# A change to a kernel

A Trainium2 kernel in raw Bass. Each change is traced through the code before it is run; then its result is given, and at the end why.

## The inputs

From the reference program:

~~~python
D_MODEL = 2048
BATCH = 1
SEQ = 256
DEPTH = 1
HEAD_DIM = 128
N_ATT_HEADS = 8
N_KV_GROUPS = 2
HEADS_PER_GROUP = N_ATT_HEADS // N_KV_GROUPS
ATT_WIDTH = N_ATT_HEADS * HEAD_DIM
KV_WIDTH = N_KV_GROUPS * HEAD_DIM
N_CONV_GROUPS = 8
CONV_WIDTH = N_CONV_GROUPS * HEAD_DIM
MIX_WIDTH = ATT_WIDTH + CONV_WIDTH
N_MIX_GROUPS = N_ATT_HEADS + N_CONV_GROUPS
N_BRANCH = 3
CMP_BLOCK = 32
CMP_STRIDE = 16
CMP_HIDDEN = 512
SLC_BLOCK = 64
N_SELECT = 16
WINDOW = 512
Q_BLOCK = 128
CONV_K = 3
PEER_HEADS = 8
N_KEYS = 128
N_EXPERTS = N_KEYS * N_KEYS
PEER_QDIM = 256
PEER_HALF = PEER_QDIM // 2
PEER_TOPK = 16
TOKEN_CHUNK = 128
ALPHA = (2.0 * DEPTH) ** 0.25
BETA = (8.0 * DEPTH) ** -0.25
LN_EPS = 1e-5
RMS_EPS = 1e-6
NEG_INF = -1e30
FORCE_BONUS = 1e4
SPLIT_SIZES = (ATT_WIDTH, KV_WIDTH, KV_WIDTH, KV_WIDTH, KV_WIDTH, KV_WIDTH, KV_WIDTH,
               N_ATT_HEADS * N_BRANCH, CONV_WIDTH, CONV_WIDTH, CONV_WIDTH)
IN_WIDTH = sum(SPLIT_SIZES)
def setup_inputs(seed: int = 0) -> dict:
    key = jax.random.key(seed)
    ks = jax.random.split(key, 24)
    L, D = DEPTH, D_MODEL
    nrm = lambda k, shape, sc: jax.random.normal(k, shape, jnp.float32) * sc
    col_scale = np.concatenate([
        np.ones(ATT_WIDTH), np.ones(KV_WIDTH), np.full(KV_WIDTH, BETA), np.ones(KV_WIDTH),
        np.full(KV_WIDTH, BETA), np.ones(KV_WIDTH), np.full(KV_WIDTH, BETA),
        np.ones(N_ATT_HEADS * N_BRANCH), np.full(CONV_WIDTH, BETA), np.ones(CONV_WIDTH),
        np.ones(CONV_WIDTH)]).astype(np.float32)
    return {
        'x': nrm(ks[0], (BATCH, SEQ, D), 1.0),
        'w_in': nrm(ks[1], (L, D, IN_WIDTH), D ** -0.5) * jnp.asarray(col_scale),
        'cmp_k_pos': nrm(ks[2], (L, CMP_BLOCK, HEAD_DIM), 0.1),
        'cmp_k_w1': nrm(ks[3], (L, CMP_BLOCK * HEAD_DIM, CMP_HIDDEN), (CMP_BLOCK * HEAD_DIM) ** -0.5),
        'cmp_k_b1': nrm(ks[4], (L, CMP_HIDDEN), 0.01),
        'cmp_k_w2': nrm(ks[5], (L, CMP_HIDDEN, HEAD_DIM), CMP_HIDDEN ** -0.5),
        'cmp_v_pos': nrm(ks[6], (L, CMP_BLOCK, HEAD_DIM), 0.1),
        'cmp_v_w1': nrm(ks[7], (L, CMP_BLOCK * HEAD_DIM, CMP_HIDDEN), (CMP_BLOCK * HEAD_DIM) ** -0.5),
        'cmp_v_b1': nrm(ks[8], (L, CMP_HIDDEN), 0.01),
        'cmp_v_w2': nrm(ks[9], (L, CMP_HIDDEN, HEAD_DIM), CMP_HIDDEN ** -0.5),
        'conv_w': nrm(ks[10], (L, CONV_K, CONV_WIDTH), 0.5),
        'head_norm_g': 1.0 + nrm(ks[11], (L, MIX_WIDTH), 0.02),
        'w_out': nrm(ks[12], (L, MIX_WIDTH, D), BETA * MIX_WIDTH ** -0.5),
        'ln1_g': 1.0 + nrm(ks[13], (L, D), 0.02),
        'ln1_b': nrm(ks[14], (L, D), 0.01),
        'w_query': nrm(ks[15], (L, D, PEER_HEADS * PEER_QDIM), D ** -0.5),
        'sub_keys': nrm(ks[16], (L, PEER_HEADS, 2, N_KEYS, PEER_HALF), PEER_HALF ** -0.5),
        'expert_u': nrm(ks[17], (L, N_EXPERTS, D), D ** -0.5),
        'expert_v': nrm(ks[18], (L, N_EXPERTS, D), BETA),
        'ln2_g': 1.0 + nrm(ks[19], (L, D), 0.02),
        'ln2_b': nrm(ks[20], (L, D), 0.01),
    }
def setup_inputs(seed=0):
    import zlib
    import numpy as np
    out = dict(_drawn_inputs(seed))
    spreads = {}
    factors = {'cmp_k_pos': 3.051, 'cmp_k_b1': 31.207, 'cmp_v_b1': 2.96, 'ln2_g': 8.508, 'ln2_b': 16.746}
    for name, (base, spread) in spreads.items():
        noise = np.random.default_rng([zlib.crc32(name.encode()), seed]).standard_normal(out[name].shape)
        drawn = base * np.exp(spread * noise) if base else spread * noise
        out[name] = __import__('jax').numpy.asarray(drawn.astype(out[name].dtype))
    for name, factor in factors.items():
        out[name] = (out[name] * factor).astype(out[name].dtype)
    return out
~~~

## The kernel

This version passes the check below. Parts that the changes do not touch are left out, as marked.

~~~python
import concourse.bass as bass
from concourse import mybir
F32 = mybir.dt.float32
F32R = mybir.dt.float32r
BF16 = mybir.dt.bfloat16
U32 = mybir.dt.uint32
ALU = mybir.AluOpType
ACT = mybir.ActivationFunctionType
AX = mybir.AxisListType
P = 128
D = 2048
SEQ = 256
KC = D // P
HD = 128
NH, NG = 8, 2
# ... lines 16 to 23 left out
NCMP = (SEQ - 32) // 16 + 1
CHID = 512
NKEY = 128
TOPK = 16
# ... lines 28 to 33 stand in the diff
LN_EPS = 1e-5
RMS_EPS = 1e-6
MASKED = 1e30
SLOPES = [2.0 ** (-8.0 * (h + 1) / NH) for h in range(NH)]
S_KV = 0
S_CMP = S_KV + 16
S_GRP = S_CMP + 64
GRP_SLOTS = 80
S_OUT = S_GRP + NG * GRP_SLOTS
S_Q = S_OUT + 64
def build(nc, x, w_in, cmp_k_pos, cmp_k_w1, cmp_k_b1, cmp_k_w2, cmp_v_pos, cmp_v_w1, cmp_v_b1, cmp_v_w2,
# ... lines 45 to 49 left out
    wout_v = w_out[0].rearrange("(k p) c -> p k c", p=P)
    wq_v = w_query[0].rearrange("(k p) c -> p k c", p=P)
# ... lines 52 to 54 left out
    def at(name, shape, dt, offset=None):
        n = 2 if dt is BF16 else 4
        for s in shape[1:]:
            n *= s
        if offset is None:
            offset, top[0] = top[0], top[0] + (n + 31) // 32 * 32
        assert offset + n <= nc.sbuf_usable_end, name
        return nc.alloc_sbuf_tensor_at(name, shape, dt, offset=offset)
    K = 1024
    o_act = top[0]
# ... lines 65 to 68 left out
    o_ring = top[0]
    w_ring = at("w_ring", [P, 4, 8, 256], F32, o_ring)
    oc = o_ring + 16 * K
    top[0] = oc + 128 * K
    xh = at("xh", [P, 2, D], F32, oc + 16 * K)
# ... lines 74 to 76 left out
    def tmp(name, shape, dt=F32):
        n = 4
        for s in shape[1:]:
            n *= s
        t = at(name, shape, dt, pos[0])
        pos[0] += (n + 31) // 32 * 32
        assert pos[0] <= oc + 112 * K, name
        return t
# ... lines 85 to 112 left out
    norm_g = tmp("norm_g", [P, 2, 4])
    kc_g = tmp("kc_g", [P, 16])
# ... lines 115 to 126 stand in the diff
    y_sb = tmp("y_sb", [P, 8, SEQ])
    sq = tmp("sq", [P, 8, SEQ])
# ... lines 129 to 134 left out
    hidT = at("hidT", [P, 2, 4, 32], F32, oc + 44 * K)
    w2 = at("w2", [P, 2, 4, HD], F32, oc + 46 * K)
# ... lines 137 to 147 stand in the diff
        n = 4
        for s in shape[1:]:
# ... lines 150 to 168 left out
    u_dot = at("u_dot", [P, NU, TOPK], F32, oc + 99 * K)
    u_act = at("u_act", [P, NU, TOPK], F32, oc + 100 * K)
    gate = at("gate", [P, NU, TOPK], F32, oc + 101 * K)
    n_max = at("n_max", [P, NU], F32, oc + 102 * K)
    g_sum = at("g_sum", [P, NU], F32, oc + 102 * K + 64)
    g_inv = at("g_inv", [P, NU], F32, oc + 102 * K + 128)
    l2st = at("l2st", [P, 2, 4, 6], F32, oc + 102 * K + 192)
# ... lines 176 to 189 stand in the diff
        tr_done tr_hi tr_lo params_T params_ok gw_hi_ok gw_ready gate_mm gate_sig gate_ok
        blk_raw blk_hi_ok blk_ready hid_mm hid_ready hidT_mm hidT_ok cmp_mm cmp_ok
# ... lines 192 to 198 stand in the diff
    s_w = [nc.alloc_semaphore(f"s_w{i}") for i in range(4)]
    s_x = [nc.alloc_semaphore(f"s_x{i}") for i in range(4)]
    s_w1 = [nc.alloc_semaphore(f"s_w1_{i}") for i in range(4)]
    s_u = [nc.alloc_semaphore(f"s_u{i}") for i in range(RU)]
    s_v = [nc.alloc_semaphore(f"s_v{i}") for i in range(RV)]
    def bview(i, *shape):
        n = 1
        for s in shape:
            n *= s
        names_ = "abc"[:len(shape)]
        if len(shape) == 1:
# ... lines 210 to 215 stand in the diff
    def _(sp):
        def load_w(c, src, after):
            if after is not None:
                sp.wait_ge(S["lo_done"], after)
            for n in range(2):
                sp.dma_start(w_ring[:, c % 4, 4 * n:4 * n + 4, :], src[:, 4 * n:4 * n + 4, :]
                             ).then_inc(s_w[c % 4], 16)
        def load_x(q):
            sp.dma_start(xh[:, :, 512 * q:512 * q + 512], x_v[:, :, 512 * q:512 * q + 512]).then_inc(s_x[q], 16)
        for c in range(4):
# ... lines 226 to 228 left out
            t, hh = divmod(c, 2)
            load_w(c, win_v[:, 8 * hh:8 * hh + 8, KV0 + 256 * t:KV0 + 256 * t + 256], None)
        with sp.Fori(0, NG) as g:
            for t in range(10):
                for hh in range(2):
                    c = 2 * t + hh
                    after = S_GRP + GRP_SLOTS * g + 4 * (c - 3) if c >= 4 else 4 + 4 * c + (S_GRP + GRP_SLOTS - 16) * g
                    if t < 2:
                        sp.wait_ge(S["lo_done"], after)
                        for b in range(2):
                            src = kv_v[t, bass.ds(g, 1), b].rearrange("g p k c -> p k (g c)")
                            sp.dma_start(w_ring[:, c % 4, :, 128 * b:128 * b + 128],
                                         src[:, 8 * hh:8 * hh + 8, :]).then_inc(s_w[c % 4], 16)
# ... lines 242 to 253 stand in the diff
                         ).then_inc(S["s_ln2row"], 16)
        for t in range(2):
            for q in range(4):
                sp.wait_ge(S["final_ok"], 4 * t + q + 1)
                sp.dma_start(out_v[:, t, 512 * q:512 * q + 512], xh[:, t, 512 * q:512 * q + 512]
                             ).then_inc(S["s_out"], 16)
        sp.wait_ge(S["s_out"], 16 * 8)
    @block.gpsimd
    def _(pool):
# ... lines 263 to 294 left out
        for i in range(16):
            if i < 4:
                pool.wait_ge(s_w[i], 32)
            else:
# ... lines 299 to 309 stand in the diff
                pool.wait_ge(S["ids_ok"], n + 1)
            if m >= RU:
                pool.wait_ge(S["dots_done"], m - RU + 1)
            nc.gpsimd.indirect_dma_start(out=u_slot[m % RU][:, :], out_offset=None, in_=expert_u[0],
                                         in_offset=bass.IndirectOffsetOnAxis(ap=eid[:, n, k:k + 1], axis=0)
# ... lines 315 to 331 stand in the diff
        def tile(kind, acc, s, lo=0, hi=8):
            for c in range(lo, hi):
                pe.wait_ge(S["lo_done"], s + c + 1)
                r = c % 4
                for kk in range(2):
                    k = 2 * c + kk
                    for b in range(2):
                        o = bank[acc][:, 256 * b:256 * b + 256]
                        half = slice(128 * b, 128 * b + 128)
                        if kind == "T":
                            w = slice(256 * kk + 128 * b, 256 * kk + 128 * b + 128)
                            pairs = ((w_hi[:, r, w], act_hi[:, k, :]), (w_hi[:, r, w], act_lo[:, k, :]),
                                     (w_lo[:, r, w], act_hi[:, k, :]))
                        else:
                            a_hi, a_lo = (act_hi, act_lo) if kind == "V" else (mix_hi, mix_lo)
                            w = slice(256 * kk, 256 * kk + 256)
                            pairs = ((a_hi[:, k, half], w_hi[:, r, w]), (a_hi[:, k, half], w_lo[:, r, w]),
                                     (a_lo[:, k, half], w_hi[:, r, w]))
                        for n, (st, mv) in enumerate(pairs):
                            ins = nc.tensor.matmul(o, st, mv, start=(k == 0 and b == 0 and n == 0),
                                                   stop=(k == KC - 1 and n == 2), skip_group_check=True)
                ins.then_inc(S["slot_used"], 1)
# ... lines 354 to 361 stand in the diff
                for t in range(2):
                    col = 128 * (2 * u + kk)
                    ins = nc.tensor.transpose(bank[4 + u % 4][:, 256 * kk + 128 * t:256 * kk + 128 * t + 128],
                                              xh[:, t, col:col + 128], ident[:, :])
            ins.then_inc(S["tr_done"], 1)
        def first_tile(n0, s, units):
            for c in range(8):
                for u in range(units[c - 1] if c else 0, units[c]):
                    transpose_unit(n0, u)
                pe.wait_ge(S["tr_lo"], n0 + c + 1)
                tile("T", 0, s, c, c + 1)
# ... lines 373 to 375 left out
        nc.tensor.transpose(bank[2][:, 0:104], prow[0:104, :], ident[0:104, 0:104]).then_inc(S["params_T"], 1)
        tile("T", 1, S_KV + 8)
        pe.wait_ge(S["gw_ready"], 1)
        for t in range(2):
            tk = slice(128 * t, 128 * t + 128)
            for k in range(KC):
# ... lines 382 to 384 left out
                ins = nc.tensor.matmul(o, act_lo[:, k, tk], gw_hi[:, k, :], start=False, stop=(k == KC - 1))
        ins.then_inc(S["gate_mm"], 1)
        pe.wait_ge(S["s_const"], 1)
        pe.wait_ge(S["params_ok"], 1)
        for kv in range(2):
            pe.wait_ge(S["blk_ready"], kv + 1)
            o = bank[(2, 4)[kv]][0:30, :]
            for j in range(32):
                q = 32 * kv + j
                pe.wait_ge(S["lo_done"], S_CMP + q + 1)
                nc.tensor.matmul(o, blk_hi[:, kv, j, :], w_hi[:, q % 4, :], start=(j == 0), stop=False)
                nc.tensor.matmul(o, blk_hi[:, kv, j, :], w_lo[:, q % 4, :], start=False, stop=False)
                nc.tensor.matmul(o, blk_lo[:, kv, j, :], w_hi[:, q % 4, :], start=False, stop=False
                                 ).then_inc(S["slot_used"], 1)
# ... lines 399 to 401 left out
        for kv in range(2):
            for m in range(4):
                o = bank[5][:, 128 * kv + 32 * m:128 * kv + 32 * m + 30]
                ins = nc.tensor.transpose(o, hid[0:30, kv, 128 * m:128 * m + 128], ident[0:30, 0:30])
        ins.then_inc(S["hidT_mm"], 1)
# ... lines 407 to 410 left out
        for g in range(NG):
            for m in range(4):
                ins = nc.tensor.matmul(bank[7][0:NCMP, 128 * g:128 * g + 128], hidT[:, 1, m, 15 * g:15 * g + 15],
                                       w2[:, 1, m, :], start=(m == 0), stop=(m == 3))
        ins.then_inc(S["cmp_mm"], 1)
        pe.wait_ge(S["cmp_ok"], 1)
        pe.wait_ge(S["gate_sig"], 1)
        with pe.Fori(0, NG) as g:
            s = S_GRP + GRP_SLOTS * g
            def score(r):
# ... lines 421 to 426 left out
                for t in range(2):
                    ins = nc.tensor.matmul(bank[3][:, 256 + 16 * t:272 + 16 * t], qT[:, r, 128 * t:128 * t + 128],
                                           kc_g[:, :], start=True, stop=True)
                ins.then_inc(S["qk_done"], 1)
            def transpose_probs(r):
# ... lines 432 to 438 left out
                for t in range(2):
                    ins = nc.tensor.transpose(bank[5][0:16, 256 + 128 * t:384 + 128 * t], scc[:, t, :], ident[:, :])
                ins.then_inc(S["pt_done"], 1)
            def attend(r):
# ... lines 443 to 450 left out
                for t, parts in ((0, parts0), (1, parts1)):
                    for n, (vv, pp) in enumerate(parts):
                        ins = nc.tensor.matmul(bank[6][:, 128 * t:128 * t + 128], vv, pp,
                                               start=(n == 0), stop=(n == len(parts) - 1))
                ins.then_inc(S["o_done"], 1)
            pe.wait_ge(S["acc_dve"], 4 * g + 1)
            tile("T", 0, s)
            pe.wait_ge(S["acc_dve"], 4 * g + 2)
            tile("V", 1, s + 8)
            pe.wait_ge(S["acc_act"], 6 * g + 1)
            tile("T", 0, s + 16)
            pe.wait_ge(S["acc_act"], 6 * g + 2)
            tile("T", 1, s + 24)
            pe.wait_ge(S["acc_act"], 6 * g + 3)
            pe.wait_ge(S["grp_ready"], g + 1)
            score(0)
            tile("T", 0, s + 32)
            transpose_probs(0)
            score(1)
            pe.wait_ge(S["acc_act"], 6 * g + 4)
            tile("T", 1, s + 40)
# ... lines 472 to 474 left out
            pe.wait_ge(S["acc_act"], 6 * g + 5)
            tile("T", 0, s + 48)
# ... lines 477 to 479 left out
            pe.wait_ge(S["acc_dve"], 4 * g + 3)
            tile("T", 1, s + 56)
            attend(2)
            transpose_probs(3)
            pe.wait_ge(S["acc_dve"], 4 * g + 4)
            tile("T", 0, s + 64)
            attend(3)
            pe.wait_ge(S["acc_act"], 6 * g + 6)
            tile("T", 1, s + 72, 0, 4)
            def mean_square(n):
                pe.wait_ge(S["squared"], 4 * g + n + 1)
                nc.tensor.matmul(bank[2 + n][:, :], ones[:, :],
                                 sq[:, 2 * n:2 * n + 2, :].rearrange("p a t -> p (a t)"),
                                 start=True, stop=True).then_inc(S["norm_mm"], 1)
            for n in range(3):
# ... lines 495 to 537 stand in the diff
                if k == 0:
# ... lines 539 to 544 stand in the diff
                                           v_slot[m % RV][:, 512 * q:512 * q + 512],
                                           start=m % (TOPK * PH) == 0, stop=m % (TOPK * PH) == TOPK * PH - 1)
                ins.then_inc(S["v_used"], 1)
    @block.scalar
    def _(act):
# ... lines 550 to 555 left out
            (b1row[0:1, 1, :], cmp_v_b1),
            (gw[:, :, :], win_v[:, :, GATE0:GATE0 + 24]),
# ... lines 558 to 563 stand in the diff
        def hi_w(s, c, n):
            for q in range(c, c + n):
                if q % 4 == 0:
                    act.wait_ge(s_w[(q // 4) % 4], s_count(s, q))
                if not (isinstance(s, int) and s + q < 4):
                    act.wait_ge(S["slot_used"], s + q - 3)
                src = w_ring[:, (q // 4) % 4, 2 * (q % 4):2 * (q % 4) + 2, :].rearrange("p k c -> p (k c)")
                nc.scalar.activation(w_hi[:, q % 4, :], src, ACT.Copy).then_inc(S["hi_done"], 1)
# ... lines 572 to 575 left out
        def transpose_hi(n0, u):
            act.wait_ge(S["tr_done"], n0 + u + 1)
            nc.scalar.activation(act_hi[:, 2 * u:2 * u + 2, :], bview(4 + u % 4, 2, SEQ), ACT.Copy
                                 ).then_inc(S["tr_hi"], 1)
# ... lines 580 to 585 left out
        nc.scalar.activation(gw_hi[:, :, :], gw[:, :, :], ACT.Copy).then_inc(S["gw_hi_ok"], 1)
        hi_w(S_KV, 8, 8)
        for kv in range(2):
            act.wait_ge(S["blk_raw"], kv + 1)
            nc.scalar.activation(blk_hi[:, kv, :, :], blk[:, :, :], ACT.Copy).then_inc(S["blk_hi_ok"], 1)
        def hi_cmp(q0, q1):
            for q in range(q0, q1):
                if q % 4 == 0:
                    act.wait_ge(s_w1[(q // 4) % 4], 16 * (q // 16 + 1))
                act.wait_ge(S["slot_used"], S_CMP + q - 3)
# ... lines 596 to 610 left out
        with act.Fori(0, NG) as g:
            s = S_GRP + GRP_SLOTS * g
            def expo(r, c):
# ... lines 614 to 622 left out
                for t in range(2):
                    ins = nc.scalar.activation(scc[:, t, 0:NCMP], scc[:, t, 0:NCMP], ACT.Exp,
                                               bias=nmx[:, 4 + t:5 + t], accum_out=sums[:, 4 + t:5 + t])
# ... lines 626 to 634 left out
            def tile_out(dst, src, end, scale=1.0):
                act.wait_ge(S["slot_used"], s + end)
                nc.scalar.activation(dst, src, ACT.Copy, scale=scale).then_inc(S["acc_act"], 1)
# ... lines 638 to 678 left out
            def mix_part(k, n0, n1):
                act.wait_ge(S["mixf_ready"], 2 * g + k + 1)
                if n0 == 0:
                    nc.scalar.activation(mix_hi[:, bass.ds(R * g, R), :], y_sb[:, 0:4, :], ACT.Copy)
                    n0 = 2
                w = 2 * (n1 - n0)
                nc.scalar.activation(mix_hi[:, bass.ds(R * g + NH + 2 * n0 - 4, w), :],
                                     y_sb[:, 2 * n0:2 * n1, :], ACT.Copy).then_inc(S["mix_hi_ok"], 1)
# ... lines 687 to 690 left out
            hi_w(s, 76, 3)
            inverse_rms(0, 3)
            hi_w(s, 80, 1)
            mix_part(0, 0, 3)
            hi_w(s, 81, 1)
            act.wait_ge(S["y_conv"], 2 * g + 2)
            square(3)
# ... lines 698 to 745 stand in the diff
                                 accum_out=g_sum[:, n:n + 1]).then_inc(S["exp_ok"], 1)
        def gelu_unit(n):
            act.wait_ge(S["dots_done"], TOPK * (n + 1))
            nc.scalar.activation(u_act[:, n, :], u_dot[:, n, :], ACT.Gelu_apprx_tanh).then_inc(S["gelu_ok"], 1)
# ... lines 750 to 772 stand in the diff
    def _(dve):
        V = nc.vector
        def lo_w(s, c, n):
            for q in range(c, c + n):
                dve.wait_ge(S["hi_done"], s + q + 1)
                src = w_ring[:, (q // 4) % 4, 2 * (q % 4):2 * (q % 4) + 2, :].rearrange("p k c -> p (k c)")
                V.tensor_tensor(w_lo[:, q % 4, :], src, w_hi[:, q % 4, :].bitcast(F32), ALU.subtract
                                ).then_inc(S["lo_done"], 1)
        def transpose_lo(n0, u):
            dve.wait_ge(S["tr_hi"], n0 + u + 1)
            V.tensor_tensor(act_lo[:, 2 * u:2 * u + 2, :], bview(4 + u % 4, 2, SEQ),
                            act_hi[:, 2 * u:2 * u + 2, :].bitcast(F32), ALU.subtract).then_inc(S["tr_lo"], 1)
# ... lines 785 to 790 left out
        V.tensor_copy(params[:, :], bank[2][:, 0:104]).then_inc(S["params_ok"], 1)
# ... lines 792 to 795 left out
        def blocks(kv):
            dve.wait_ge(S["slot_used"], S_KV + 8 * (kv + 1))
            for g in range(NG):
                for hh in range(2):
                    src = bank[kv][:, 256 * g + 16 * hh:256 * g + 16 * hh + 240].rearrange("p (n s) -> p s n", s=16)
                    add = params[:, 40 + 32 * kv + 16 * hh:56 + 32 * kv + 16 * hh].unsqueeze(2).to_broadcast([P, 16, NCMP])
                    V.tensor_tensor(blk[:, 16 * hh:16 * hh + 16, 15 * g:15 * g + 15], src, add, ALU.add)
            dve.drain().then_inc(S["blk_raw"], 1)
            dve.drain().then_inc(S["acc_dve"], 1)
# ... lines 805 to 809 left out
        def lo_cmp(q0, q1):
            for q in range(q0, q1):
                dve.wait_ge(S["hi_done"], S_CMP + q + 1)
                V.tensor_tensor(w_lo[:, q % 4, :], w1_ring[:, (q // 4) % 4, q % 4, :],
                                w_hi[:, q % 4, :].bitcast(F32), ALU.subtract).then_inc(S["lo_done"], 1)
# ... lines 815 to 834 left out
        with dve.Fori(0, NG) as g:
# ... lines 836 to 838 left out
            def bias(r):
# ... lines 840 to 854 left out
            def scale(r):
# ... lines 856 to 935 left out
            def normed(k, n0, n1):
                for n in range(n0, n1):
                    dve.wait_ge(S["rms_ok"], 4 * g + n + 1)
                    for b in range(2 * n, 2 * n + 2):
                        ins = V.scalar_tensor_tensor(y_sb[:, b, :], y_sb[:, b, :], norm_g[:, b // 4, b % 4:b % 4 + 1],
# ... lines 941 to 943 left out
                ins.then_inc(S["mixf_ready"], 1)
            def mix_part(k, n0, n1):
                dve.wait_ge(S["mix_hi_ok"], 2 * g + k + 1)
                if n0 == 0:
                    V.tensor_tensor(mix_lo[:, bass.ds(R * g, R), :], y_sb[:, 0:4, :],
                                    mix_hi[:, bass.ds(R * g, R), :].bitcast(F32), ALU.subtract)
                    n0 = 2
                w = 2 * (n1 - n0)
                blocks_ = bass.ds(R * g + NH + 2 * n0 - 4, w)
                V.tensor_tensor(mix_lo[:, blocks_, :], y_sb[:, 2 * n0:2 * n1, :],
                                mix_hi[:, blocks_, :].bitcast(F32), ALU.subtract).then_inc(S["mix_ready"], 1)
            normed(0, 0, 3)
            lo_w(s, 80, 1)
            conv_out(1, 1, 80)
            mix_part(0, 0, 3)
# ... lines 959 to 977 stand in the diff
                V.bn_aggr(mv[:, t, :], st[:, t, :, :])
            dve.drain().then_inc(done_var, 1)
# ... lines 980 to 982 left out
        def norm_cols(buf, mv, rs_, g_row, b_row, q, ready, tiles=(0, 1)):
            cols = slice(512 * q, 512 * q + 512)
            for t in tiles:
                V.scalar_tensor_tensor(buf[:, t, cols], buf[:, t, cols], mv[:, t, 0:1], g_row[:, cols],
                                       ALU.subtract, ALU.mult)
            dve.drain()
            for t in tiles:
                ins = V.scalar_tensor_tensor(buf[:, t, cols], buf[:, t, cols], rs_[:, t:t + 1], b_row[:, cols],
# ... lines 991 to 1011 stand in the diff
            dve.drain()
            for a in range(2):
# ... lines 1014 to 1054 left out
        def dot(n, k):
            m = TOPK * n + k
            dve.wait_ge(s_u[m % RU], 16 * (m // RU + 1))
            V.scalar_tensor_tensor(u_slot[m % RU][:, :], u_slot[m % RU][:, :], 1.0, xh[:, n // PH, :], ALU.mult, ALU.mult,
                                   accum_out=u_dot[:, n, k:k + 1]).then_inc(S["dots_done"], 1)
        def gates_of(n):
            dve.wait_ge(S["exp_ok"], n + 1)
            V.reciprocal(g_inv[:, n:n + 1], g_sum[:, n:n + 1])
            dve.wait_ge(S["gelu_ok"], n + 1)
            dve.drain()
# ... lines 1065 to 1074 stand in the diff
                V.bn_stats(l2st[:, t, q, :], xh[:, t, 512 * q:512 * q + 512])
            dve.drain()
            V.bn_aggr(l2mv[:, t, :], l2st[:, t, :, :])
            dve.drain().then_inc(S["var2_ok"], 1)
        def finish(t):
            dve.wait_ge(S["std2_ok"], t + 1)
            V.reciprocal(l2rs[:, t:t + 1], l2rs[:, t:t + 1])
# ... lines 1082 to 1102 stand in the diff
_INS = ['x', 'w_in', 'cmp_k_pos', 'cmp_k_w1', 'cmp_k_b1', 'cmp_k_w2', 'cmp_v_pos', 'cmp_v_w1', 'cmp_v_b1',
        'cmp_v_w2', 'conv_w', 'head_norm_g', 'w_out', 'ln1_g', 'ln1_b', 'w_query', 'sub_keys', 'expert_u',
# ... lines 1105 to 1120 left out
~~~

## The check

Each version is built for the chip and then run in the instruction-level simulator with its race detector on. The run must end, and the outputs must be finite and agree with the reference within bounds. A version can fail by a data race, a semaphore race, a deadlock, NaN or inf, wrong values, a read of memory that it has not written, or a refusal by the build. The simulator fills memory that was never written with NaN and refuses most reads of bytes that still belong to an earlier tile.

## Change 1, to the kernel above

~~~diff
--- before.py
+++ after.py
@@ -28,6 +28,8 @@
 NU = 16
 RU = 8
 RV = 8
+LAG = 2
+DVE_PICKS = tuple((n, k) for n in (NU - 2, NU - 1) for k in (2, 5, 8, 11, 14))
 PH = 8
 ALPHA = 2.0 ** 0.25
 SCALE = HD ** -0.5
@@ -115,12 +117,8 @@
     vc_g = tmp("vc_g", [16, HD])
     ones = tmp("ones", [P, P])
     onerow = tmp("onerow", [1, 32])
-    eps = tmp("eps", [P, 2])
     b1row = tmp("b1row", [1, 2, CHID])
     gsig = tmp("gsig", [P, 2, 3 * NH])
-    lnst = tmp("lnst", [P, 2, 8, 6])
-    lnmv = tmp("lnmv", [P, 2, 2])
-    lnrs = tmp("lnrs", [P, 2])
     assert pos[0] <= oc + 96 * K, pos[0] - oc
     c_sb = tmp("c_sb", [P, 2, SEQ])
     cv = tmp("cv", [P, 2, SEQ])
@@ -137,11 +135,10 @@
     gw = at("gw", [P, KC, 24], F32, oc + 50 * K)
     gw_hi = at("gw_hi", [P, KC, 24], F32R, oc + 52 * K)
     gw_lo = at("gw_lo", [P, KC, 24], F32R, oc + 54 * K)
-    ln_g = at("ln_g", [P, D], F32, oc + 112 * K)
-    ln_b = at("ln_b", [P, D], F32, oc + 120 * K)
-    skeys = at("skeys", [P, 16, P], F32, oc + 32 * K)
-    skT = at("skT", [P, 16, P], F32, oc + 40 * K)
-    qp = at("qp", [P, 2, 2, SEQ], F32, oc + 48 * K)
+    hT = at("hT", [P, KC, SEQ], F32, o_act)
+    skeys = at("skeys", [P, 16, P], F32, o_act + 16 * K)
+    ln_g = at("ln_g", [P, D], F32, o_act + 24 * K)
+    ln_b = at("ln_b", [P, D], F32, oc + 64 * K)
     scores = at("scores", [P, 16, 2, NKEY], F32, oc + 112 * K)
     rpos = [oc + 104 * K]
     def rtmp(name, shape, dt=F32):
@@ -176,14 +173,24 @@
     l2mv = at("l2mv", [P, 2, 2], F32, oc + 102 * K + 384)
     l2rs = at("l2rs", [P, 2], F32, oc + 102 * K + 416)
     eps2 = at("eps2", [P, 1], F32, oc + 102 * K + 448)
-    u_slot = [at(f"u_slot{i}", [P, D], F32, (oc + 64 * K if i < 4 else o_act - 32 * K) + 8 * K * i) for i in range(RU)]
-    v_slot = [at(f"v_slot{i}", [P, D], F32, o_act + 32 * K + 8 * K * i if i < 6 else oc + 32 * K + 8 * K * (i - 6))
-              for i in range(RV)]
+    u_home = [o_act + 16 * K + 8 * K * i for i in range(4)] + [oc + 64 * K + 8 * K * i for i in range(4)]
+    v_home = [oc + 32 * K, oc + 40 * K] + [o_ring + 8 * K * i for i in range(4)] + [o_act, o_act + 8 * K]
+    u_slot = [at(f"u_slot{i}", [P, D], F32, u_home[i]) for i in range(RU)]
+    v_slot = [at(f"v_slot{i}", [P, D], F32, v_home[i]) for i in range(RV)]
     diag = at("diag", [P, 2, TOPK, P], F32, oc + 48 * K)
     ln2g_sb = at("ln2g_sb", [P, D], F32, oc + 112 * K)
     ln2b_sb = at("ln2b_sb", [P, D], F32, oc + 120 * K)
     ident = at("ident", [P, P], F32)
     iota16 = at("iota16", [P, 16], F32)
+    skT = at("skT", [P, 16, P], F32)
+    qp = at("qp", [P, 2, 2, SEQ], F32)
+    eps = at("eps", [P, 2], F32)
+    lnst = at("lnst", [P, 2, 8, 6], F32)
+    lnmv = at("lnmv", [P, 2, 2], F32)
+    lnrs = at("lnrs", [P, 2], F32)
+    lnnb = at("lnnb", [P, 2], F32)
+    lnrow = at("lnrow", [32, P], F32)
+    lncol = at("lncol", [P, 32], F32)
     psum_all = nc.alloc_psum_tensor("psum_all", [P, 8, 512], F32)
     bank = [psum_all[:, i, :] for i in range(8)]
     names = """s_ident s_const s_small s_cw2 s_skeys s_lnrow s_ln2row s_out
@@ -192,7 +199,8 @@
         hi_done lo_done slot_used acc_act acc_dve grp_ready
         qk_done biased exps probs_ready pt_done pt_act pt_dve o_done y_att
         squared y_conv norm_mm rms_ok mixf_ready mix_hi_ok mix_ready
-        var_ok std_ok ln1_done sk_mm sk_ok score_mm score_ok
+        var_ok std_ok shift_ok xn_dve xn_act xt_mm hT_act hT_dve h1_ok lncol_mm lncol_ok s_lncol
+        sk_mm sk_ok wq_used q0_mm qp_ok score_mm score_ok v_dve
         ids_ok exp_ok dots_done gelu_ok coef_ok diag_ok v_used acc_taken eps2_ok var2_ok std2_ok
         final_ok""".split()
     S = {n: nc.alloc_semaphore(n) for n in names}
@@ -210,6 +218,8 @@
             return bank[i][:, 0:n]
         return bank[i][:, 0:n].rearrange("p (%s) -> p %s" % (" ".join(names_), " ".join(names_)),
                                          **dict(zip(names_, shape)))
+    def pe_count(m):
+        return m + 1 - sum(1 for n, k in DVE_PICKS if TOPK * n + k <= m)
     block_cm = nc.Block()
     block = block_cm.__enter__()
     @block.sync
@@ -242,12 +252,15 @@
                         continue
                     col = (0, 256, C0, U0, B0, C0 + 256, U0 + 256, B0 + 256)[t - 2] + 512 * g
                     load_w(c, win_v[:, 8 * hh:8 * hh + 8, bass.ds(col, 256)], after)
-        for s0, view in ((S_OUT, wout_v), (S_Q, wq_v)):
-            with sp.Fori(0, 4) as j:
-                for c in range(4):
-                    t, hh = divmod(c, 2)
-                    load_w(c, view[:, 8 * hh:8 * hh + 8, bass.ds(512 * j + 256 * t, 256)],
-                           s0 + 16 * j + 4 * (c - 3))
+        with sp.Fori(0, 4) as j:
+            for c in range(4):
+                t, hh = divmod(c, 2)
+                load_w(c, wout_v[:, 8 * hh:8 * hh + 8, bass.ds(512 * j + 256 * t, 256)], S_OUT + 16 * j + 4 * (c - 3))
+        for c in range(2 * PH):
+            h, hh = divmod(c, 2)
+            if c >= 4:
+                sp.wait_ge(S["wq_used"], c - 3)
+            load_w(c, wq_v[:, 8 * hh:8 * hh + 8, 256 * h:256 * h + 256], S_Q + 4 * (c - 3) if c < 4 else None)
         sp.wait_ge(S["ids_ok"], NU)
         for row, src in ((ln2g_sb, ln2_g), (ln2b_sb, ln2_b)):
             sp.dma_start(row[:, :], src.partition_broadcast(P).rearrange("p a d -> p (a d)")
@@ -299,11 +312,16 @@
                 pool.wait_ge(S["lo_done"], S_CMP + 4 * (i - 3))
             pool.dma_start(w1_ring[:, i % 4, :, :], w1_v[i // 8][:, 4 * (i % 8):4 * (i % 8) + 4, :]
                            ).then_inc(s_w1[i % 4], 16)
-        pool.wait_ge(S["lo_done"], S_CMP + 64)
+        pool.wait_ge(S["slot_used"], S_OUT + 8)
+        pool.dma_start(skeys[:, :, :], sub_keys[0].rearrange("h c n d -> n (h c) d")).then_inc(S["s_skeys"], 16)
         pool.dma_start(ln_g[:, :], ln1_g.partition_broadcast(P).rearrange("p a d -> p (a d)")).then_inc(S["s_lnrow"], 16)
         pool.dma_start(ln_b[:, :], ln1_b.partition_broadcast(P).rearrange("p a d -> p (a d)")).then_inc(S["s_lnrow"], 16)
-        pool.wait_ge(S["slot_used"], S_Q)
-        pool.dma_start(skeys[:, :, :], sub_keys[0].rearrange("h c n d -> n (h c) d")).then_inc(S["s_skeys"], 16)
+        pool.wait_ge(S["s_lnrow"], 32)
+        pool.wait_ge(S["xt_mm"], 8)
+        nc.gpsimd.tensor_tensor(xh[:, 1, :], xh[:, 1, :], ln_g[:, :], ALU.mult)
+        pool.drain()
+        nc.gpsimd.tensor_tensor(xh[:, 1, :], xh[:, 1, :], ln_b[:, :], ALU.add)
+        pool.drain().then_inc(S["h1_ok"], 1)
         def gather_u(n, k):
             m = TOPK * n + k
             if k == 0:
@@ -315,17 +333,24 @@
                                          ).then_inc(s_u[m % RU], 16)
         def gather_v(n, k):
             m = TOPK * n + k
+            if m == 2:
+                pool.wait_ge(S["wq_used"], 2 * PH)
             if m >= RV:
-                pool.wait_ge(S["v_used"], m - RV + 1)
+                old = divmod(m - RV, TOPK)
+                if old in DVE_PICKS:
+                    pool.wait_ge(S["v_dve"], DVE_PICKS.index(old) + 1)
+                else:
+                    pool.wait_ge(S["v_used"], pe_count(m - RV))
             nc.gpsimd.indirect_dma_start(out=v_slot[m % RV][:, :], out_offset=None, in_=expert_v[0],
                                          in_offset=bass.IndirectOffsetOnAxis(ap=eid[:, n, k:k + 1], axis=0)
                                          ).then_inc(s_v[m % RV], 16)
-        for k in range(TOPK):
-            gather_u(0, k)
+        for n in range(LAG):
+            for k in range(TOPK):
+                gather_u(n, k)
         for n in range(NU):
             for k in range(TOPK):
-                if n + 1 < NU:
-                    gather_u(n + 1, k)
+                if n + LAG < NU:
+                    gather_u(n + LAG, k)
                 gather_v(n, k)
     @block.tensor
     def _(pe):
@@ -354,8 +379,6 @@
         def transpose_unit(n0, u):
             if u % 2 == 0 and n0 == 0:
                 pe.wait_ge(s_x[u // 2], 16)
-            if u % 2 == 0 and n0:
-                pe.wait_ge(S["ln1_done"], u // 2 + 1)
             if n0 + u >= 4:
                 pe.wait_ge(S["tr_lo"], n0 + u - 3)
             for kk in range(2):
@@ -495,43 +518,82 @@
                 mean_square(n)
             tile("T", 1, s + 72, 4, 8)
             mean_square(3)
-        pe.wait_ge(S["mix_ready"], 2 * NG - 1)
-        with pe.Fori(0, 4) as j:
+        def out_tiles(j):
             for t in range(2):
                 pe.wait_ge(S["acc_dve"], 1 + 4 * NG + 2 * j + t)
                 tile("M", t, S_OUT + 16 * j + 8 * t, 0, 7)
                 pe.wait_ge(S["mix_ready"], 2 * NG)
                 tile("M", t, S_OUT + 16 * j + 8 * t, 7, 8)
-        pe.wait_ge(S["acc_dve"], 2 + 4 * NG + 8)
-        first_tile(8, S_Q, (3, 4, 5, 6, 7, 8, 8, 8))
+        pe.wait_ge(S["mix_ready"], 2 * NG - 1)
+        with pe.Fori(0, 3) as j:
+            out_tiles(j)
+        pe.wait_ge(S["s_lncol"], 32)
+        nc.tensor.transpose(bank[2][:, 0:32], lnrow[0:32, :], ident[0:32, 0:32]).then_inc(S["lncol_mm"], 1)
         pe.wait_ge(S["s_skeys"], 16)
-        pe.wait_ge(S["tr_lo"], 16)
         for n in range(4):
             for i in range(4):
                 ins = nc.tensor.transpose(bank[4 + n][:, 128 * i:128 * i + 128], skeys[:, 4 * n + i, :], ident[:, :])
             ins.then_inc(S["sk_mm"], 1)
-        def scores_of(h, b):
-            pe.wait_ge(S["acc_act"], 6 * NG + h + 1)
-            for t in range(2):
+        out_tiles(3)
+        def transpose_h(u):
+            if u % 2 == 0:
+                pe.wait_ge(S["xn_dve"], u // 2 + 1)
+                pe.wait_ge(S["xn_act"], u // 2 + 1)
+            if u < 4:
+                pe.wait_ge(S["sk_ok"], u + 1)
+            else:
+                pe.wait_ge(S["hT_act"], u - 3)
+                pe.wait_ge(S["hT_dve"], u - 3)
+            for kk in range(2):
+                for t in range(2):
+                    col = 128 * (2 * u + kk)
+                    ins = nc.tensor.transpose(bank[4 + u % 4][:, 256 * kk + 128 * t:256 * kk + 128 * t + 128],
+                                              xh[:, t, col:col + 128], ident[:, :])
+            ins.then_inc(S["xt_mm"], 1)
+        def query_half(h, c, b, t0, t1, k0, k1, last):
+            for k in range(k0, k1):
+                q = 2 * h + k // 8
+                if k % 8 == 0:
+                    pe.wait_ge(s_w[q % 4], 480 + 32 * (q // 4 + 1))
+                if h == 0 and t0 == 0 and k % 2 == 0:
+                    pe.wait_ge(S["hT_act"], k // 2 + 1)
+                    pe.wait_ge(S["hT_dve"], k // 2 + 1)
+                ins = nc.tensor.matmul(bank[b][:, 256 * c + 128 * t0:256 * c + 128 * t1],
+                                       w_ring[:, q % 4, k % 8, 128 * c:128 * c + 128],
+                                       hT[:, k, 128 * t0:128 * t1], start=(k == 0), stop=(k == KC - 1))
+                if last and k % 8 == 7:
+                    ins.then_inc(S["wq_used"], 1)
+                elif c == 1 and k == KC - 1:
+                    ins.then_inc(S["q0_mm"], 1)
+        def scores_of(h, b, t0, t1, ready):
+            pe.wait_ge(S["qp_ok"], ready)
+            for t in range(t0, t1):
                 for c in range(2):
                     ins = nc.tensor.matmul(bank[2 + b][:, 256 * t + 128 * c:256 * t + 128 * c + 128],
-                                           qp[:, b, c, 128 * t:128 * t + 128],
-                                           skT[:, bass.ds(2 * h + c, 1), :].rearrange("p a n -> p (a n)"),
+                                           qp[:, b, c, 128 * t:128 * t + 128], skT[:, 2 * h + c, :],
                                            start=True, stop=True)
             ins.then_inc(S["score_mm"], 1)
-        def odd_tile(j):
-            tile("T", 1, S_Q + 16 * j + 8, 0, 4)
-            pe.wait_ge(S["sk_ok"], 4)
-            scores_of(2 * j, 0)
-            tile("T", 1, S_Q + 16 * j + 8, 4, 8)
-        odd_tile(0)
-        with pe.Fori(1, 4) as j:
-            pe.wait_ge(S["acc_act"], 6 * NG + 2 * j - 1)
-            tile("T", 0, S_Q + 16 * j, 0, 2)
-            scores_of(2 * j - 1, 1)
-            tile("T", 0, S_Q + 16 * j, 2, 8)
-            odd_tile(j)
-        scores_of(7, 1)
+        pe.wait_ge(S["acc_dve"], 2 + 4 * NG + 8)
+        for u in range(8):
+            transpose_h(u)
+            if u >= 3:
+                query_half(0, 0, 0, 0, 1, 2 * (u - 3), 2 * (u - 2), False)
+        query_half(0, 0, 0, 0, 1, 10, KC, False)
+        query_half(0, 1, 0, 0, 1, 0, KC, False)
+        query_half(0, 0, 1, 1, 2, 0, KC, False)
+        scores_of(0, 0, 0, 1, 1)
+        query_half(0, 1, 1, 1, 2, 0, KC, True)
+        for h in range(1, PH):
+            b = (h - 1) % 2
+            if h > 1:
+                pe.wait_ge(S["qp_ok"], h)
+            query_half(h, 0, b, 0, 2, 0, KC, False)
+            if h == 1:
+                scores_of(0, 1, 1, 2, 2)
+            else:
+                scores_of(h - 1, 1 - b, 0, 2, h + 1)
+            query_half(h, 1, b, 0, 2, 0, KC, True)
+        scores_of(PH - 1, (PH - 2) % 2, 0, 2, PH + 1)
         for n in range(NU):
             for k in range(TOPK):
                 m = TOPK * n + k
@@ -539,6 +601,8 @@
                     pe.wait_ge(S["diag_ok"], n + 1)
                 if m == TOPK * PH:
                     pe.wait_ge(S["acc_taken"], 1)
+                if (n, k) in DVE_PICKS:
+                    continue
                 pe.wait_ge(s_v[m % RV], 16 * (m // RV + 1))
                 for q in range(4):
                     ins = nc.tensor.matmul(bank[4 + q][:, :], diag[:, n % 2, k, :],
@@ -558,6 +622,8 @@
         ]
         for dst, src in small:
             act.dma_start(dst, src).then_inc(S["s_small"], 16)
+        act.dma_start(lnrow[0:16, :], ln1_g[0].rearrange("(b c) -> b c", c=P)).then_inc(S["s_lncol"], 16)
+        act.dma_start(lnrow[16:32, :], ln1_b[0].rearrange("(b c) -> b c", c=P)).then_inc(S["s_lncol"], 16)
         for kv in range(2):
             act.dma_start(w2[:, kv, :, :], (cmp_k_w2, cmp_v_w2)[kv][0].rearrange("(m p) d -> p m d", p=P)
                            ).then_inc(S["s_cw2"], 16)
@@ -698,48 +764,31 @@
             hi_w(s, 82, 2)
             inverse_rms(3, 4)
             mix_part(1, 3, 4)
-        with act.Fori(0, 4) as j:
+        with act.Fori(0, 3) as j:
             hi_w(S_OUT + 16 * j, 4, 16)
+        act.wait_ge(S["lncol_mm"], 1)
+        nc.scalar.activation(lncol[:, :], bank[2][:, 0:32], ACT.Copy).then_inc(S["lncol_ok"], 1)
+        for n in range(4):
+            act.wait_ge(S["sk_mm"], n + 1)
+            nc.scalar.activation(skT[:, 4 * n:4 * n + 4, :].rearrange("p a n -> p (a n)"), bank[4 + n][:, :],
+                                 ACT.Copy).then_inc(S["sk_ok"], 1)
+            if n == 1:
+                hi_w(S_OUT + 48, 4, 2)
+        hi_w(S_OUT + 48, 6, 10)
         nc.scalar.activation(lnrs[:, :], eps[:, :], ACT.Sqrt)
         act.drain()
         act.wait_ge(S["var_ok"], 1)
         nc.scalar.activation(lnrs[:, :], lnmv[:, :, 1], ACT.Sqrt, bias=eps[:, 1:2]).then_inc(S["std_ok"], 1)
+        act.wait_ge(S["shift_ok"], 1)
+        for q in range(4):
+            cols = slice(512 * q, 512 * q + 512)
+            nc.scalar.activation(xh[:, 1, cols], xh[:, 1, cols], ACT.Identity, bias=lnnb[:, 1:2], scale=lnrs[:, 1:2]
+                                 ).then_inc(S["xn_act"], 1)
         for u in range(8):
-            transpose_hi(8, u)
-            if u >= 4:
-                hi_w(S_Q, u, 1)
-        def head_out(h, b, slots):
-            act.wait_ge(S["slot_used"], slots)
-            nc.scalar.activation(qp[:, b, :, :], bview(b, 2, SEQ), ACT.Copy).then_inc(S["acc_act"], 1)
-        def score_out(h, b):
-            act.wait_ge(S["score_mm"], h + 1)
-            nc.scalar.activation(scores[:, bass.ds(2 * h, 2), :, :], bview(2 + b, 2, 2, NKEY), ACT.Copy
-                                 ).then_inc(S["score_ok"], 1)
-        def sub_keys_out():
-            for n in range(4):
-                act.wait_ge(S["sk_mm"], n + 1)
-                nc.scalar.activation(skT[:, 4 * n:4 * n + 4, :].rearrange("p a n -> p (a n)"), bank[4 + n][:, :],
-                                     ACT.Copy).then_inc(S["sk_ok"], 1)
-        def q_rest(j, last):
-            s = S_Q + 16 * j
-            hi_w(s, 8, 4)
-            head_out(2 * j, 0, s + 8)
-            if isinstance(j, int) and j == 0:
-                sub_keys_out()
-            hi_w(s, 12, 3)
-            score_out(2 * j, 0)
-            hi_w(s, 15, 1 if last else 5)
-            head_out(2 * j + 1, 1, s + 16)
-        q_rest(0, False)
-        def q_body(j, last):
-            hi_w(S_Q + 16 * j, 4, 2)
-            score_out(2 * j - 1, 1)
-            hi_w(S_Q + 16 * j, 6, 2)
-            q_rest(j, last)
-        with act.Fori(1, 3) as j:
-            q_body(j, False)
-        q_body(3, True)
-        score_out(7, 1)
+            act.wait_ge(S["xt_mm"], u + 1)
+            nc.scalar.activation(hT[:, 2 * u, :], bank[4 + u % 4][:, 0:SEQ], ACT.Identity,
+                                 bias=lncol[:, 16 + 2 * u:17 + 2 * u], scale=lncol[:, 2 * u:2 * u + 1]
+                                 ).then_inc(S["hT_act"], 1)
         def expo_gate(n):
             act.wait_ge(S["ids_ok"], n + 1)
             nc.scalar.activation(g_exp[:, n, :], b_val[:, n, :], ACT.Exp, bias=n_max[:, n:n + 1],
@@ -750,23 +799,46 @@
         def diagonals(n):
             act.wait_ge(S["coef_ok"], n + 1)
             if n >= 2:
-                act.wait_ge(S["v_used"], TOPK * (n - 1))
+                act.wait_ge(S["v_used"], pe_count(TOPK * (n - 1) - 1))
             for k in range(TOPK):
+                if (n, k) in DVE_PICKS:
+                    continue
                 ins = nc.scalar.activation(diag[:, n % 2, k, :], ident[:, :], ACT.Copy, scale=gate[:, n, k:k + 1])
             ins.then_inc(S["diag_ok"], 1)
         def root(t):
             act.wait_ge(S["var2_ok"], t + 1)
             nc.scalar.activation(l2rs[:, t:t + 1], l2mv[:, t, 1:2], ACT.Sqrt, bias=eps2[:, 0:1]
                                  ).then_inc(S["std2_ok"], 1)
-        act.wait_ge(S["score_ok"], 8)
-        expo_gate(0)
+        def query_out(h, b, t0, t1):
+            if h == 0 and t0 == 0:
+                act.wait_ge(S["q0_mm"], 1)
+            else:
+                act.wait_ge(S["wq_used"], 2 * h + 2)
+            nc.scalar.activation(qp[:, b, :, 128 * t0:128 * t1], bview(b, 2, SEQ)[:, :, 128 * t0:128 * t1], ACT.Copy
+                                 ).then_inc(S["qp_ok"], 1)
+        def score_out(h, b, t0, t1, done):
+            act.wait_ge(S["score_mm"], done)
+            nc.scalar.activation(scores[:, 2 * h + t0:2 * h + t1, :, :],
+                                 bview(2 + b, 2, 2, NKEY)[:, t0:t1, :, :], ACT.Copy).then_inc(S["score_ok"], 1)
+        query_out(0, 0, 0, 1)
+        score_out(0, 0, 0, 1, 1)
+        query_out(0, 1, 1, 2)
+        score_out(0, 1, 1, 2, 2)
+        for h in range(1, PH):
+            b = (h - 1) % 2
+            query_out(h, b, 0, 2)
+            if h == 3:
+                expo_gate(0)
+            if h == 5:
+                expo_gate(1)
+            score_out(h, b, 0, 2, h + 2)
         act.wait_ge(S["eps2_ok"], 1)
         for n in range(NU):
-            if n + 1 < NU:
+            if 1 < n + 1 < NU:
                 expo_gate(n + 1)
             gelu_unit(n)
             diagonals(n)
-            if n == PH + 1:
+            if n == PH + LAG:
                 root(0)
         root(1)
     @block.vector
@@ -959,19 +1031,23 @@
             lo_w(s, 81, 3)
             normed(1, 3, 4)
             mix_part(1, 3, 4)
-        with dve.Fori(0, 4) as j:
-            s = S_OUT + 16 * j
+        def out_rows(j, t):
+            dve.wait_ge(S["slot_used"], S_OUT + 16 * j + 8 * t + 8)
+            cols = xh[:, :, bass.ds(512 * j + 256 * t, 256)]
+            V.scalar_tensor_tensor(cols, cols, ALPHA, bview(t, 2, 256), ALU.mult, ALU.add).then_inc(S["acc_dve"], 1)
+            dve.drain()
+            for tt in range(2):
+                V.bn_stats(lnst[:, tt, bass.ds(2 * j + t, 1), :].rearrange("p a s -> p (a s)"),
+                           xh[:, tt, bass.ds(512 * j + 256 * t, 256)])
+        with dve.Fori(0, 3) as j:
             for t in range(2):
-                lo_w(s, 8 * t + 4, 7)
-                dve.wait_ge(S["slot_used"], s + 8 * t + 8)
-                cols = xh[:, :, bass.ds(512 * j + 256 * t, 256)]
-                V.scalar_tensor_tensor(cols, cols, ALPHA, bview(t, 2, 256), ALU.mult, ALU.add
-                                       ).then_inc(S["acc_dve"], 1)
-                dve.drain()
-                for tt in range(2):
-                    V.bn_stats(lnst[:, tt, bass.ds(2 * j + t, 1), :].rearrange("p a s -> p (a s)"),
-                               xh[:, tt, bass.ds(512 * j + 256 * t, 256)])
-                lo_w(s, 8 * t + 11, 1)
+                lo_w(S_OUT + 16 * j, 8 * t + 4, 7)
+                out_rows(j, t)
+                lo_w(S_OUT + 16 * j, 8 * t + 11, 1)
+        lo_w(S_OUT + 48, 4, 7)
+        out_rows(3, 0)
+        lo_w(S_OUT + 48, 11, 5)
+        out_rows(3, 1)
         def mean_rstd(st, mv, rs_, done_var, done_std):
             dve.drain()
             for t in range(2):
@@ -991,21 +1067,25 @@
                                              ALU.mult, ALU.add)
             ins.then_inc(ready, 1)
         mean_rstd(lnst, lnmv, lnrs, S["var_ok"], S["std_ok"])
+        V.scalar_tensor_tensor(lnnb[:, :], lnmv[:, :, 0], -1.0, lnrs[:, :], ALU.mult, ALU.mult).then_inc(S["shift_ok"], 1)
+        for q in range(4):
+            cols = slice(512 * q, 512 * q + 512)
+            V.tensor_scalar(xh[:, 0, cols], xh[:, 0, cols], lnmv[:, 0, 0:1], lnrs[:, 0:1], ALU.subtract, ALU.mult
+                            ).then_inc(S["xn_dve"], 1)
+        dve.wait_ge(S["lncol_ok"], 1)
+        for u in range(8):
+            dve.wait_ge(S["xt_mm"], u + 1)
+            V.tensor_scalar(hT[:, 2 * u + 1, :], bank[4 + u % 4][:, SEQ:2 * SEQ], lncol[:, 2 * u + 1:2 * u + 2],
+                            lncol[:, 17 + 2 * u:18 + 2 * u], ALU.mult, ALU.add).then_inc(S["hT_dve"], 1)
         dve.wait_ge(S["s_lnrow"], 32)
-        norm_cols(xh, lnmv, lnrs, ln_g, ln_b, 0, S["ln1_done"])
-        norm_cols(xh, lnmv, lnrs, ln_g, ln_b, 1, S["ln1_done"])
-        for u in range(8):
-            transpose_lo(8, u)
-            if u >= 4:
-                lo_w(S_Q, u, 1)
-            if u in (1, 3):
-                norm_cols(xh, lnmv, lnrs, ln_g, ln_b, 2 + u // 2, S["ln1_done"])
-        lo_w(S_Q, 8, 12)
-        with dve.Fori(1, 3) as j:
-            lo_w(S_Q + 16 * j, 4, 16)
-        lo_w(S_Q + 48, 4, 12)
+        V.tensor_tensor(xh[:, 0, :], xh[:, 0, :], ln_g[:, :], ALU.mult)
+        dve.drain()
+        V.tensor_tensor(xh[:, 0, :], xh[:, 0, :], ln_b[:, :], ALU.add)
+        dve.drain()
         def ids(n):
             t, h = divmod(n, PH)
+            if n < PH:
+                dve.wait_ge(S["score_ok"], (1, 3, 4, 5, 6, 7, 8, 9)[h])
             src = scores[:, 2 * h + t, :, :]
             for a in range(2):
                 V.max(t_val[:, a, 0:8], src[:, a, :])
@@ -1065,10 +1145,10 @@
             V.scalar_tensor_tensor(gate[:, n, :], u_act[:, n, :], g_inv[:, n:n + 1], g_exp[:, n, :],
                                    ALU.mult, ALU.mult).then_inc(S["coef_ok"], 1)
         def take(t):
-            dve.wait_ge(S["v_used"], TOPK * PH * (t + 1))
+            dve.wait_ge(S["v_used"], pe_count(TOPK * PH * (t + 1) - 1))
             for q in range(4):
                 cols = xh[:, t, 512 * q:512 * q + 512]
-                ins = V.scalar_tensor_tensor(cols, cols, ALPHA, bank[4 + q][:, :], ALU.mult, ALU.add)
+                ins = V.scalar_tensor_tensor(cols, cols, 1.0 if t else ALPHA, bank[4 + q][:, :], ALU.mult, ALU.add)
             ins.then_inc(S["acc_taken"], 1)
             dve.drain()
             for q in range(4):
@@ -1082,21 +1162,33 @@
             dve.drain()
             for q in range(4):
                 norm_cols(xh, l2mv, l2rs, ln2g_sb, ln2b_sb, q, S["final_ok"], (t,))
-        dve.wait_ge(S["score_ok"], 8)
+        def add_pick(n, k):
+            m = TOPK * n + k
+            dve.wait_ge(s_v[m % RV], 16 * (m // RV + 1))
+            V.scalar_tensor_tensor(xh[:, 1, :], v_slot[m % RV][:, :], gate[:, n, k:k + 1], xh[:, 1, :], ALU.mult, ALU.add)
+            dve.drain().then_inc(S["v_dve"], 1)
+        V.memset(eps2[:, :], LN_EPS).then_inc(S["eps2_ok"], 1)
         ids(0)
-        V.memset(eps2[:, :], LN_EPS).then_inc(S["eps2_ok"], 1)
         for n in range(NU):
+            if n == PH:
+                dve.wait_ge(S["h1_ok"], 1)
             for k in range(TOPK):
                 dot(n, k)
-                if k == 0 and n:
+                if k == 2 and n:
                     gates_of(n - 1)
                 if k == 1 and n + 1 < NU:
                     ids(n + 1)
-                if k == 2 and n == PH + 1:
+                if k == 4 and n == PH + LAG:
                     take(0)
         gates_of(NU - 1)
+        V.tensor_scalar(xh[:, 1, :], xh[:, 1, :], ALPHA, None, ALU.mult)
+        dve.drain()
+        for n, k in DVE_PICKS[:len(DVE_PICKS) // 2]:
+            add_pick(n, k)
         dve.wait_ge(S["s_ln2row"], 32)
         finish(0)
+        for n, k in DVE_PICKS[len(DVE_PICKS) // 2:]:
+            add_pick(n, k)
         take(1)
         finish(1)
     block_cm.__exit__(None, None, None)
~~~

### Trace

1. Hunks in order.
- Constants `LAG = 2`, `DVE_PICKS` (units 14, 15; k = 2, 5, 8, 11, 14).
- `eps`, `lnst`, `lnmv`, `lnrs` leave the `tmp` area.
- New homes for `hT`, `skeys`, `ln_g`, `ln_b`.
- `u_slot` and `v_slot` move; `skT`, `qp`, `eps`, `lnst`, `lnmv`, `lnrs`, `lnnb`, `lnrow`, `lncol` are appended at `top[0]`.
- New semaphores, and `pe_count`.
- SP: the `wq_v` loads are unrolled, on `lo_done` and `wq_used`.
- Pool: `skeys`, `ln_g`, `ln_b` loads after `slot_used`; affine of `xh[:, 1]`; gathers with `LAG`.
- PE: `ln1_done` wait removed; `out_tiles`; `lnrow` and `skeys` transposes (banks 2, 4 to 7); `transpose_h`; fp32 `query_half` (banks 0, 1); `scores_of` (banks 2, 3); picks skipped.
- ACT: `lnrow` loads; `lncol`, `skT`, `xh[:, 1]`, even `hT` blocks; `query_out`, `score_out`.
- DVE: `out_rows`, `lnnb`, `xh[:, 0]`, odd `hT` blocks, `score_ok` waits, `add_pick`.

2. Space. The new tensors take 8192 + 4096 + 32 + 384 + 32 + 32 + 32 + 512 + 128 = 13440 bytes per partition. The sizes behind `o_ring` (lines 65 to 68) and `nc.sbuf_usable_end` are not printed, so the total cannot be formed.

3. Slot numbers. `S_CMP` = 16, `S_GRP` = 80, `S_OUT` = 240, `S_Q` = 304. `hi_w(S_OUT + 48, 4, 2)` and `hi_w(S_OUT + 48, 6, 10)` cover q = 4 to 15, ending at slot 303. DVE `lo_w(…, 4, 7)` and `lo_w(…, 11, 5)` cover the same q. `hi_done`, `lo_done` and `slot_used` all end at 304. SP's first four `wq_v` loads wait `lo_done` ≥ 292, 296, 300, 304, which are all reached.

4. `s_w` count. Each ring slot is loaded once for KV (32), five times per group for two groups (320), and four times for `wout_v` (128), giving 480. This matches `480 + 32 * (q // 4 + 1)`: q = 0 waits 512, q = 15 waits 608.

5. `wq_used`. In `query_half(0, 1, 0, 0, 1, 0, KC, False)` only `q0_mm` rises. With `last` true there are two increments per head, at k = 7 and k = 15, for 16 in all. SP load c = 4 overwrites ring slot 0 after `wq_used` ≥ 1, raised by the final reader of q = 0. Load c = 15 waits 12, the last read of q = 11 in slot 3. The ring is closed by those waits.

6. Early transposes. Does the `lnrow` transpose into bank 2 meet ACT's `inverse_rms` reads? PE has passed `pe.wait_ge(S["mix_ready"], 2 * NG)`, which follows `rms_ok` through `normed`. ACT copies `lncol` and `skT` only after `lncol_mm` and `sk_mm`. A cycle would need the PE transposes to depend on later ACT work; they come after `out_tiles(2)`, which needs slots up to 287, and ACT's loop has issued up to slot 291. No cycle forms.

7. Aliases at `o_act`. `skeys` and `ln_g` are loaded after `slot_used` ≥ 248, when the "T" and "V" tiles that read `act_hi` and `act_lo` are finished. `u_slot[0]` and `u_slot[1]` reuse those bytes after `ids_ok`, which DVE raises after its `ln_g`, `ln_b` use; Pool's own use ends with `pool.drain()` ahead of the gathers. `v_slot[2..7]` sit on the ring and on `hT`, behind `pool.wait_ge(S["wq_used"], 2 * PH)` at m = 2. What else lives at `oc + 64 * K` when `ln_b` lands is partly in unprinted lines.

8. LayerNorm 1 split. DVE writes `lnnb` from `lnrs` right after `mean_rstd`, whose tail (lines 980 to 982) is left out. ACT waits `shift_ok` before its `xh[:, 1, cols]` writes. `transpose_h(u)` waits `xn_dve` and `xn_act` ≥ u // 2 + 1 for columns 256u to 256u + 255, inside block u // 2. The indices agree.

9. Readers of the `transpose_h` banks. Unit u writes `bank[4 + u % 4]`, columns 0 to 511, all 128 partitions, then raises `xt_mm`. ACT does `act.wait_ge(S["xt_mm"], u + 1)` and reads `bank[4 + u % 4][:, 0:SEQ]`. DVE does `dve.wait_ge(S["xt_mm"], u + 1)` and reads `bank[4 + u % 4][:, SEQ:2 * SEQ]`. Is anything ordering these two reads?
- u = 0: ACT's preceding waits are `shift_ok`, `var_ok`, `xt_mm` ≥ 1. DVE's are `lncol_ok` ≥ 1, raised much earlier by the `lncol` copy, and `xt_mm` ≥ 1. Both read bank 4.
- u = 3: both are released by `xt_mm` ≥ 4 and read bank 7.
- u = 7: both are released by `xt_mm` ≥ 8, again bank 7. PE's waits on `hT_act` and `hT_dve` ≥ 4 order only the PE write after the unit 3 readers.
DVE never waits on `hT_act`, and ACT never waits on `hT_dve`. The removed `transpose_lo(8, u)` carried `dve.wait_ge(S["tr_hi"], n0 + u + 1)`, which put the DVE read after the ACT read of the same bank; that order has left with it. The Trainium skill, "PSUM — Partial Sum Buffer", states that a ScalarE read and a VectorE read on one bank and quadrant collide even at disjoint columns, and that PSUM is to be guarded by bank and quadrant, not by address. Two engines access one bank with no order, on all eight trips and on every schedule.

10. Query banks. Head 0 uses bank 0 for t = 0 and bank 1 for t = 1; groups in one bank run in sequence, so a later `start=True` clears bits of finished sums only. Head 1 writes bank 0 after `query_half(0, 1, 1, …)`, which follows `qp_ok` ≥ 1 in `scores_of(0, 0, 0, 1, 1)`. Head h > 1 waits `qp_ok` ≥ h, the copy of head h − 2 out of the same bank (for h = 2, head 0's bank 1 copy). The score banks are rewritten after a `qp_ok` count that ACT raises behind the earlier `score_out` in its queue, with no wait on `score_ok`; this is a weaker, later suspicion.

11. `ids`. `score_ok` is 1 for head 0, t = 0, 2 for t = 1, then h + 2. The tuple `(1, 3, …, 9)` matches, and units 8 to 15 follow the wait for 9.

12. Expert phase. `pe_count(255)` = 246, the number of `v_used` increments; m = 255 (k = 15) is no pick, so `stop` is still issued. `diagonals(15)` waits `pe_count(223)` = 224. `xh[:, 1]` is scaled by `ALPHA` once after the last `dot`, and `take(1)` uses 1.0. `gather_v` for m = 234 waits `v_dve` ≥ 1, which needs `gates_of(15)`; all `gather_u` were issued by n = 13, `diag_ok` 15 needs `v_used` ≥ 208, and `gelu_unit(15)` follows. `take(0)` at n = 10 precedes dots whose gathers sit behind `gather_v(8, …)`; the first eight need only `v_used` ≤ 128, and `dot(10, 4)` needs `gather_u(10, 4)`, issued after `gather_v(8, 3)`. That is satisfiable.

13. Weighing. Counts and slot reuse close on the printed lines; space and a few aliases cannot be settled from them. The unordered ACT and DVE reads of banks 4 to 7 in step 9 are present on every schedule, and the first of them come before the query and expert phases. The forecast is a data race in the form of a PSUM bank conflict, first on bank 4 at u = 0.

Verdict before the run: it fails with a data race (chance of passing: 17 in 100).

### Result

The version failed with a data race.

~~~text
PsumBankConflict: PSUM bank conflict (core 0): Activation READ(psum_all) and the earlier DVE READ(psum_all) both use PSUM bank 4, partitions 0-31, and nothing orders them: the earlier instruction is DVE instruction #552 and engine Activation is only synchronized with DVE instructions through #548.
Prior Instruction I-9110 : DVE TensorScalarPtr wait:S[xt_mm]>=1 out=[dt.float32@hT_105_set+256:[[4096, 128], [1, 256]]] in=[dt.float32@psum_all_set+2304:[[4096, 128], [1, 256]], dt.float32@lncol_163_set+1:[[32, 128], [1, 1]], dt.float32@lncol_163_set+17:[[32, 128], [1, 1]]] op0=AluOpType.mult reverse0=False op1=AluOpType.add reverse1=False apply_transpose=False is_tensor_scalar_addr=False is_scalar_tensor_tensor=False is_tensor_tensor_scan=False negate_second_output=False  update:S[hT_dve]++1
Current Instruction I-7753 : ACT Activation wait:S[xt_mm]>=1 out=[dt.float32@hT_105_set:[[4096, 128], [1, 256]]] in=[dt.float32@psum_all_set+2048:[[4096, 128], [1, 256]], dt.float32@lncol_163_set+16:[[32, 128], [1, 1]], dt.float32@lncol_163_set:[[32, 128], [1, 1]], 0] func=ActivationFunctionType.Identity  update:S[hT_act]++1
~~~

## Trying a fix

Step 9 found it: the Activation read of bank 4 (`psum_all_set+2048`) and the DVE read (`+2304`, instruction #552) each wait only for `xt_mm` ≥ 1. DVE's read needs a wait for `hT_act` ≥ u + 1, restoring the deleted `tr_hi` order.

~~~diff
--- before.py
+++ after.py
@@ -1076,4 +1076,5 @@
         for u in range(8):
             dve.wait_ge(S["xt_mm"], u + 1)
+            dve.wait_ge(S["hT_act"], u + 1)
             V.tensor_scalar(hT[:, 2 * u + 1, :], bank[4 + u % 4][:, SEQ:2 * SEQ], lncol[:, 2 * u + 1:2 * u + 2],
                             lncol[:, 17 + 2 * u:18 + 2 * u], ALU.mult, ALU.add).then_inc(S["hT_dve"], 1)
~~~

Each DVE read now follows ACT's read of that bank. PE's waits for `hT_act` and `hT_dve` ≥ u − 3 put both ahead of unit u's write, and so ahead of ACT's next read there. ACT's loop waits for `hT_dve` only through PE, and only for unit u − 4, whose DVE read needs ACT's earlier unit u − 4, so no cycle forms, and no count or byte changes. The query and score banks close on the printed counts. Left-out aliases and later phases that never ran remain the main risk. Chance of passing: 80 in 100.

The patched version passed the check.

The pass confirms the added wait: the only line patched now orders each DVE read after ACT's read of the same bank. It cures the fault by the needed order. It gives up the overlap of the two reads within one unit; ACT can still read the next bank beside DVE. No other printed place needs the same mend. The pass does not test the order on hardware, since the patched version was not run on a chip.

## Why change 1 failed

The rule is from the Trainium skill, "PSUM — Partial Sum Buffer": a ScalarE read and a VectorE read of one bank and quadrant collide even at disjoint columns. Before the change, `dve.wait_ge(S["tr_hi"], n0 + u + 1)` in `transpose_lo` ordered the reads that these two replaced in banks 4 to 7.

A chip would be harmed wherever the two reads overlap in time (not run): by that page, overlapping reads raise `PSUM_COLLISION`, status 1004, and mostly return wrong data.

The trace in hindsight. Step 9 decided it and holds.

The accepted build settles step 2's space doubt. Step 10's score-bank suspicion concerns lines that the patched version keeps. There the `qp_ok` count does the work of a `score_ok` wait: ACT raises it behind the earlier `score_out` in its in-order queue, and the simulator reported nothing. Steps 2, 6 (`inverse_rms` body), 7 (`oc + 64 * K`, lines 65 to 68) and 8 (tail of `mean_rstd`) rested on left-out lines.

To carry over. When a change splits the evacuation of one PSUM bank between ScalarE and VectorE by columns, check that one engine waits on the other's completion, directly or through another engine, or that the two never share a bank and quadrant; a shared wait on the producer's semaphore orders neither.
